# A change to a kernel

A Trainium2 kernel in Tile. Each change is traced through the code before it is run; then its result is given, and at the end why.

## The inputs

From the reference program:

~~~python
D_MODEL = 1024
BATCH = 1
SEQ = 2048
DEPTH = 1
CHUNK = 64
MEM_LEN = 256
EPS = 1e-6
NEG = -1e30
FOX_HEAD_DIM = 64
D_FOX = 3 * D_MODEL // 4
FOX_HEADS = D_FOX // FOX_HEAD_DIM
Q_BLOCK = 128
D_S5 = 3 * D_MODEL // 4
S5_GROUP = 16
S5_GROUPS = D_S5 // S5_GROUP
S5_STATE = 64
D_MEM = D_MODEL // 2
MEM_HEADS = 4
MEM_HEAD_DIM = D_MEM // MEM_HEADS
N_BRANCH = 3
IN_SIZES = (D_FOX, D_FOX, D_FOX, FOX_HEADS, D_FOX,
            D_S5, D_S5,
            D_MEM, D_MEM,
            N_BRANCH * D_MODEL)
N_IN = sum(IN_SIZES)
kernel_name = "hybrid_fox_s5_memory_gated_block"
~~~

The reference program's inputs, by name, type and shape:

~~~text
x: float32 [1, 2048, 1024]
mem: float32 [1, 256, 1024]
g_norm: float32 [1, 1024]
g_mem_norm: float32 [1, 1024]
g_final: float32 [1024]
w_in: float32 [1, 1024, 8716]
b_forget: float32 [1, 12]
b_merge: float32 [1, 3072]
w_mem_kv: float32 [1, 1024, 1024]
lam_re: float32 [1, 48, 64]
lam_im: float32 [1, 48, 64]
log_step: float32 [1, 48]
s5_b_re: float32 [1, 48, 64, 16]
s5_b_im: float32 [1, 48, 64, 16]
s5_c_re: float32 [1, 48, 16, 64]
s5_c_im: float32 [1, 48, 16, 64]
s5_d: float32 [1, 768]
w_glu: float32 [1, 768, 768]
b_glu: float32 [1, 768]
w_proj_fox: float32 [1, 768, 1024]
w_proj_s5: float32 [1, 768, 1024]
w_proj_mem: float32 [1, 512, 1024]
w_out: float32 [1, 1024, 1024]
~~~

## The kernel

This version passes the check below. Parts that the changes do not touch are left out, as marked.

~~~python
from contextlib import nullcontext
import concourse.bass as bass
import concourse.tile as tile
from concourse import mybir
F32 = mybir.dt.float32
F32R = mybir.dt.float32r
BF16 = mybir.dt.bfloat16
AF = mybir.ActivationFunctionType
ALU = mybir.AluOpType
AX = mybir.AxisListType
PSUM = bass.MemoryType.PSUM
D = 1024
L = 2048
NC = 4
CW = 512
KD = 8
ML = 256
DF = 768
H = 12
DH = 64
DM = 512
HM = 4
EPS = 1e-6
NEG = -1e30
TILES = [(n, i) for n, k in (("u", 6), ("v", 4), ("gs", 6), ("qm", 4), ("gm", 4), ("q", 6), ("k", 6), ("gf", 6), ("gl", 24))
         for i in range(k)]
NV = 268
COL0 = {"q": 0, "k": 768, "v": 1536, "fl": 2304, "gf": 2316, "u": 3084, "gs": 3852,
        "qm": 4620, "gm": 5132, "gl": 5644}
RATE = [1.7, 2.0, 4.0]
TB = 6
WARM = 40
GB = 5
PACE = 0.67
PSB = {"A": 2, "B": 3, "C": 2, "F": 1}
PS2 = {"A": 2, "B": 1, "C": 2, "F": 2, "M": 1}
def fl32(ap):
    return ap.bitcast(F32)
class Layer:
    def __init__(self, tc, ins, out):
        self.tc, self.nc, self.i, self.out = tc, tc.nc, ins, out
        self.nfa = 0
    def pool(self, name, bufs=1, space=None, side=None):
        kw = dict(name=name, bufs=bufs)
        if space is not None:
            kw["space"] = space
        if side is not None:
            kw["side"] = side
        cm = self.tc.tile_pool(**kw)
        p = cm.__enter__()
        return p, (lambda: cm.__exit__(None, None, None))
    def dram(self, name, shape, dt=F32):
        return self.tc.dram_tile(shape, dt, name=name)
    def setup(self):
        nc, i = self.nc, self.i
        self.const, self.close_const = self.pool("const", side="right")
        self.wp, self.close_wp = self.pool("wp", side="right")
        self.ps, self.close_ps = self.pool("ps", space=PSUM)
        c = self.const
        self.eps = c.tile([128, 1], F32, name="eps")
        nc.vector.memset(self.eps, EPS)
        warm = c.tile([128, 1], F32, name="warm")
        nc.scalar.activation(warm, self.eps, AF.Sqrt)
        self.ident = c.tile([128, 128], F32, name="ident")
        nc.scalar.dma_start(out=self.ident, in_=i["ident"])
        self.g1 = c.tile([128, KD], F32, name="g1")
        nc.scalar.dma_start(out=self.g1, in_=i["g_norm"])
        self.identb = c.tile([128, 128], BF16, name="identb")
        nc.vector.tensor_copy(self.identb, self.ident)
        pw = self.psC()
        for n in range(WARM):
            nc.tensor.matmul(pw[:, :128], self.identb, self.identb, start=True, stop=True)
        s = {}
        for n, sh, dt in (
            ("qh", [DF, L], F32), ("ql", [DF, L], F32), ("kh", [DF, L], F32), ("kl", [DF, L], F32),
            ("vs", [H, 128, 16, DH], F32), ("gf", [DF, L], F32), ("gs", [DF, L], F32),
            ("gl", [3 * D, L], F32), ("gm", [DM, L], F32), ("qmh", [DM, L], F32), ("qml", [DM, L], F32),
            ("u", [6, 8, 128, 256], F32), ("kd", [48, 16, 128], F32), ("yx", [DF, L], F32), ("yc", [6, 8, 128, 256], F32),
            ("ys", [DF, L], F32), ("ym", [DM, L], F32), ("mp", [D, CW], F32), ("mg", [D, L], F32),
            ("mkh", [128, HM, ML], F32), ("mkl", [128, HM, ML], F32),
            ("mvh", [128, 2, DM], F32), ("mvl", [128, 2, DM], F32),
        ):
            s[n] = self.dram("s_" + n, sh, dt)
        self.s = s
    def constants(self):
        nc, i, c = self.nc, self.i, self.const
        self.mask = c.tile([128, 128], F32, name="mask")
        nc.sync.dma_start(out=self.mask, in_=i["mask"])
        self.gmn = c.tile([128, KD], F32, name="gmn")
        nc.sync.dma_start(out=self.gmn, in_=i["g_mem_norm"])
        self.bm = c.tile([128, 24], F32, name="bm")
        nc.sync.dma_start(out=self.bm, in_=i["b_merge"])
        self.nf = c.tile([128, 16, H], F32, name="nf")
        self.bf = c.tile([H, 1], F32, name="bf")
        nc.sync.dma_start(out=self.bf, in_=i["b_forget"])
        self.bg = c.tile([128, 6], F32, name="bg")
# ... lines 97 to 99 left out
    def psum(self, tag):
        return self.ps.tile([128, 512], F32, tag=tag, name="ps" + tag, bufs=self.banks[tag])
    def psA(self):
        return self.psum("A")
    def psB(self):
        return self.psum("B")
    def psC(self):
        return self.psum("C")
    def psF(self):
        return self.psum("F")
    def psFA(self):
        self.nfa = 1 - self.nfa
        return self.psum("AF"[self.nfa])
    def load_w(self, src, shape, pool=None, bufs=2):
        raw = self.wp.tile([128, 4 * NV], F32, tag="wraw", name="wraw", bufs=2)
        k, m = shape
        n = k * m
        self.nc.sync.dma_start(out=raw[:, :n], in_=src)
        hi, lo = ((pool or self.wp).tile([128, n if bufs == 1 else 1024], F32R, tag=t, name=t, bufs=bufs) for t in ("whi", "wlo"))
        self.split(hi[:, :n], lo[:, :n], raw[:, :n])
        return (hi[:, :n].rearrange("p (k m) -> p k m", k=k), lo[:, :n].rearrange("p (k m) -> p k m", k=k))
    def mm3(self, out, a, b, first, last):
        self.te("matmul", out, a[0], b[0], start=first, stop=False)
        self.te("matmul", out, a[0], b[1], start=False, stop=False)
        self.te("matmul", out, a[1], b[0], start=False, stop=last)
    def te(self, op, *a, **k):
        f = getattr(self.nc.tensor, op)
        if not self.chain:
            return f(*a, **k)
        with self.tc.issue_after(self.pe.ins) if self.pe else nullcontext():
            self.pe = f(*a, **k)
    def rsqrt(self, p, out, ssq, n):
        nc = self.nc
        v = p.tile([128, n], F32, tag="nv", name="nv", bufs=2)
        t = p.tile([128, n], F32, tag="nt", name="nt", bufs=2)
        nc.vector.tensor_scalar(out=v, in0=ssq, scalar1=1.0 / D, scalar2=EPS, op0=ALU.mult, op1=ALU.add)
        nc.scalar.activation(t, v, AF.Sqrt)
        nc.vector.reciprocal(out, t)
        nc.vector.tensor_mul(t, out, out)
        nc.vector.tensor_mul(t, t, v)
        nc.vector.tensor_scalar(out=t, in0=t, scalar1=-0.5, scalar2=1.5, op0=ALU.mult, op1=ALU.add)
        nc.vector.tensor_mul(out, out, t)
    def norm_T(self, src, nt, g, hi, lo, p, xb, split=False):
        nc = self.nc
        ssq = p.tile([128, 4], F32, tag="ssq", name="ssq", bufs=2)
        rst = p.tile([128, 4], F32, tag="rst", name="rst", bufs=2)
        xs = []
        for t in range(nt):
            x = p.tile([128, D], F32, tag="x", name="x", bufs=xb)
            nc.sync.dma_start(out=x, in_=src[t * 128:(t + 1) * 128, :])
            j = p.tile([128, D], F32, tag="junk", name="junk", bufs=1)
            nc.scalar.activation(j, x, AF.Square, accum_out=ssq[:, t:t + 1])
            xs.append(x)
        self.rsqrt(p, rst[:, :nt], ssq[:, :nt], nt)
        for t in range(nt):
            if t % 2 and split:
                nc.scalar.activation(xs[t], xs[t], AF.Copy, scale=rst[:, t:t + 1])
            else:
                nc.vector.tensor_scalar(out=xs[t], in0=xs[t], scalar1=rst[:, t:t + 1], scalar2=None, op0=ALU.mult)
        for k in range(KD):
            ps = self.psB()
            for t in range(nt):
                nc.tensor.transpose(ps[:, t * 128:(t + 1) * 128], xs[t][:, k * 128:(k + 1) * 128], self.ident)
            w = nt * 128
            nc.scalar.activation(hi[:, k, :], ps[:, :w], AF.Copy, scale=g[:, k:k + 1])
            nc.vector.scalar_tensor_tensor(out=lo[:, k, :], in0=ps[:, :w], scalar=g[:, k:k + 1],
                                           in1=fl32(hi[:, k, :]), op0=ALU.mult, op1=ALU.subtract)
    def open_h(self):
        hB, self.close_hB = self.pool("hB", side="left")
        self.ev, self.close_ev = self.pool("ev", side="left")
        hA, self.close_hA = self.pool("hA", side="left")
        self.hT = [tuple((hA, hB)[c // 2].tile([128, KD, CW], F32R, name=f"h{n}{c}") for n in "hl") for c in range(NC)]
    def norm_x(self, p, c, h=None):
        hi, lo = self.hT[c]
        a, n = (0, CW) if h is None else (h * 256, 256)
        src = self.i["x"][c * CW + a:c * CW + a + n, :]
        self.norm_T(src, n // 128, self.g1, hi[:, :, a:a + n], lo[:, :, a:a + n], p, 7, h == 0)
    def evt(self, tag, dt):
        return self.ev.tile([128, CW], dt, tag=tag, name=tag, bufs=2)
    def proj_mm(self, ps, w, c, a=0, n=CW):
        hh, hl = self.hT[c]
        ts = slice(a, a + n)
        for k in range(KD):
            self.mm3(ps[:, ts], (w[0][:, k, :], w[1][:, k, :]), (hh[:, k, ts], hl[:, k, ts]), k == 0, k == KD - 1)
    def proj_chunk(self, kind, j, w, c, ps=None):
        nc, s = self.nc, self.s
        if ps is None:
            ps = self.psF() if c >= 2 and kind == "gl" else self.psFA()
            self.proj_mm(ps, w, c)
        r = slice(j * 128, (j + 1) * 128)
        cs = slice(c * CW, (c + 1) * CW)
        if kind in ("q", "k", "qm"):
            sc = 0.125 if kind == "q" else 1.0
            hi = self.evt("ehi", F32R)
            lo = self.evt("elo", F32R)
            nc.scalar.activation(hi, ps, AF.Copy, scale=sc)
            if kind == "q":
                nc.vector.scalar_tensor_tensor(out=lo, in0=ps, scalar=sc, in1=fl32(hi), op0=ALU.mult, op1=ALU.subtract)
            else:
                nc.vector.tensor_sub(lo, ps, fl32(hi))
            nc.sync.dma_start(out=s[kind + "h"][r, cs], in_=fl32(hi))
            nc.sync.dma_start(out=s[kind + "l"][r, cs], in_=fl32(lo))
        elif kind in ("gf", "gs", "gm"):
            o = self.evt("ehi", F32)
            nc.scalar.activation(o, ps, AF.Tanh, scale=0.5)
            nc.vector.scalar_tensor_tensor(out=o, in0=o, scalar=1.0, in1=ps, op0=ALU.add, op1=ALU.mult)
            nc.sync.dma_start(out=s[kind][r, cs], in_=o)
        elif kind == "gl":
            o = self.evt("ehi", F32)
            nc.scalar.activation(o, ps, AF.Tanh, bias=self.bm[:, j:j + 1], scale=0.5)
            nc.sync.dma_start(out=s[kind][r, cs], in_=o)
        elif kind == "u":
# ... lines 212 to 214 left out
    def w_tile(self, n, pool=None, bufs=2):
        kind = TILES[n][0]
        return self.load_w(self.i["w_in"][n], (4, 256) if kind == "v" else (8, 128), pool, bufs)
    def load_v(self, src, n, p):
        raw = self.wp.tile([128, 4 * NV], F32, tag="wraw", name="wraw", bufs=2)
        self.nc.sync.dma_start(out=raw[:, :4 * n], in_=src)
        w = [p.tile([128, 4 * NV], F32R, tag=t, name=t, bufs=3)[:, :4 * n] for t in ("vhi", "vlo")]
        self.split(w[0], w[1], raw[:, :4 * n])
        return tuple(x.rearrange("p (k m) -> p k m", k=4) for x in w)
    def proj_v(self, g, p):
# ... lines 225 to 229 left out
        for t in range(16):
# ... lines 231 to 237 left out
            o = self.ev.tile([128, 4, DH], F32, tag="ehi", name="ev_v", bufs=2)
            nc.scalar.copy(o, ps[:, :256].rearrange("p (h d) -> p h d", h=4))
            nc.sync.dma_start(out=s["vs"][g * 4:(g + 1) * 4, :, t, :].rearrange("h p d -> p h d"), in_=o)
            if g == 0:
                if t % 4 == 0:
                    zt = p.tile([128, 4, H], F32, tag="zt", name="zt", bufs=2)
# ... lines 244 to 251 left out
    def forget(self, p):
        nc, z = self.nc, self.fz
        e = p.tile([H, L], F32, name="fe")
        nc.vector.scalar_tensor_tensor(out=e, in0=z, scalar=-1.0, in1=z, op0=ALU.mult, op1=ALU.max)
        nc.scalar.activation(e, e, AF.Exp, scale=-1.0)
        nc.scalar.activation(e, e, AF.Ln, bias=1.0)
        nc.vector.scalar_tensor_tensor(out=z, in0=z, scalar=0.0, in1=e, op0=ALU.min, op1=ALU.subtract)
        one = p.tile([H, 1], F32, name="fo")
# ... lines 260 to 265 left out
    def proj_kv(self, p):
        nc, s = self.nc, self.s
        mh = p.tile([128, KD, ML], F32R, name="mh")
        ml = p.tile([128, KD, ML], F32R, name="ml")
        self.norm_T(self.i["mem"], 2, self.gmn, mh, ml, p, 2)
        for j in range(HM):
# ... lines 272 to 275 left out
            o = self.ev.tile([128, 2, ML], F32R, tag="ehi", name="ev_k", bufs=2)
# ... lines 277 to 297 left out
    def proj(self):
        p, close = self.pool("x", side="right")
        self.norm_x(p, 0, 0)
        self.constants()
        ws = [self.w_tile(0), self.w_tile(1), self.w_tile(2, p, 1)]
        pss = [self.psA(), self.psA(), self.psF()]
        npc = 0
        for h in range(2):
            if h:
                self.norm_x(p, 0, 1)
            for n in range(3):
                self.proj_mm(pss[n], ws[n], 0, h * 256, 256)
        for c in range(NC):
            if c:
                self.norm_x(p, c)
            for n in range(3):
                if c:
                    pss[n], npc = self.psum("CCAAF"[npc % 5]), npc + 1
                    self.proj_mm(pss[n], ws[n], c)
                self.proj_chunk(*TILES[n], ws[n], c, pss[n])
        close()
        def tiles(a, b):
            for n in range(a, b):
                w = self.w_tile(n)
                for c in range(2 if TILES[n][0] == "gl" else NC):
                    self.proj_chunk(*TILES[n], w, c)
                    yield
        p, close = self.pool("x2", side="right")
        kv = self.proj_kv(p)
        for a, b in ((3, 6), (10, 11)):
            for n, _ in enumerate(tiles(a, b)):
                if n % 2 == 0:
                    next(kv, None)
        for _ in kv:
            pass
        close()
        p, close = self.pool("x3", side="right")
        self.fz = p.tile([H, L], F32, name="fz")
        for g in range(3):
            self.proj_v(g, p)
            if g == 0:
                self.forget(p)
        close()
        def side():
            for gen, rate in ((self.gen_s5(), RATE[0]), (self.gen_glu(), RATE[1]), (self.gen_mem(), RATE[2])):
                for _ in gen:
                    yield 1.0 / rate
            self.open_fox()
            yield 1e9
        side = side()
        due = 0.0
        for _ in tiles(11, len(TILES)):
            due += 1.0
            while due > 0.0:
                due -= next(side, 1e9)
        for _ in side:
            pass
# ... lines 355 to 370 left out
    def s5_exp(self, p, out, x):
        v = self.nc.vector
        n, r, a = (p.tile([128, 24], F32, tag=f"e{q}", name=f"e{q}") for q in range(3))
        b = p.tile([128, 24], mybir.dt.int32, tag="e3", name="e3")
# ... lines 375 to 385 left out
    def s5_reduce(self, t, n):
        v = self.nc.vector
        v.tensor_scalar(out=n, in0=t, scalar1=0.15915494309189535, scalar2=12582912.0, op0=ALU.mult, op1=ALU.add)
        v.tensor_scalar(out=n, in0=n, scalar1=-12582912.0, scalar2=None, op0=ALU.add)
        for c in (6.28125, 2029.0 / 1048576.0, 3.0199159819e-7):
            v.scalar_tensor_tensor(out=t, in0=n, scalar=-c, in1=t, op0=ALU.mult, op1=ALU.add)
# ... lines 392 to 404 left out
        for _ in range(2):
# ... lines 406 to 408 left out
    def cmul(self, outr, outi, ar, ai, br, bi, t):
        v = self.nc.vector
        v.tensor_mul(outr, ar, br)
        v.tensor_mul(t, ai, bi)
        v.tensor_sub(outr, outr, t)
        v.tensor_mul(outi, ar, bi)
        v.tensor_mul(t, ai, br)
        v.tensor_add(outi, outi, t)
    def s5_prep(self, q, p):
        nc, v, i = self.nc, self.nc.vector, self.i
        N = 24
        t24 = lambda pool, n: pool.tile([128, N], F32, tag=n, name=n)
# ... lines 421 to 433 left out
        ang = p.tile([128, 9, N], F32, name="ang")
        an = p.tile([128, 9, N], F32, name="an")
        sn = self.wi = q.tile([128, 9, N], F32, name="sn")
        cs = self.wr = q.tile([128, 9, N], F32, name="cs")
# ... lines 438 to 442 left out
        pr = self.pr = q.tile([128, 9, N], F32, name="pr")
        pi = self.pi = q.tile([128, 9, N], F32, name="pi")
# ... lines 445 to 452 left out
        self.prr = q.tile([128, 8, N], F32, name="prr")
        self.pir = q.tile([128, 8, N], F32, name="pir")
# ... lines 455 to 471 left out
        br, bi, tb = (q.tile([128, 512], F32, tag=n, name="b" + n)[:, :N * 16].rearrange("p (n h) -> p n h", h=16)
# ... lines 473 to 475 left out
        self.bbr, self.bbi, self.cr, self.ci = (q.tile([128, N, 16], F32, name=n) for n in ("bbr", "bbi", "cr", "ci"))
# ... lines 477 to 480 left out
        self.dd = q.tile([16, 48, 16], F32, name="dd")
        nc.sync.dma_start(out=self.dd, in_=i["s5_d"].rearrange("o (g h) -> o g h", h=16).partition_broadcast(16))
        v.tensor_mul(self.dd, self.dd, self.ident[0:16, 0:16].unsqueeze(1).to_broadcast([16, 48, 16]))
        self.m3 = [q.tile([128, 2, 128], F32, name=f"m3{a}") for a in range(2)]
        for a in range(2):
            nc.vector.memset(self.m3[a], 0.0)
    def s5_pair(self, q, a):
        nc, v, s = self.nc, self.nc.vector, self.s
        sh = [128, 8, 16]
        t = lambda n, w, bufs=1: q.tile([128, w], F32, tag=n, name=n, bufs=bufs)
        u = q.tile([128, 2, 256], F32, tag="u", name="u", bufs=1)
# ... lines 492 to 498 left out
        ps = self.psB()
# ... lines 500 to 504 left out
        z = q.tile([128, 2, 144], F32, tag="z", name="z", bufs=1)
        bb = q.tile([128, 2, 16], F32, tag="bb", name="bb", bufs=1)
# ... lines 507 to 519 left out
        ps = self.psB()
        for g in range(2):
            last = nc.tensor.matmul(ps[0:16, g * 128:(g + 1) * 128], bb[:, g, :], z[:, g, 0:128], start=True, stop=True)
        kd = q.tile([16, 2, 128], F32, tag="kd", name="kd", bufs=1)
# ... lines 524 to 554 left out
        rb = self.rho[:, a:a + 1].to_broadcast([128, 256])
# ... lines 556 to 559 left out
        hs = q.tile([128, 2, 256], F32, tag="hs", name="hs", bufs=1)
# ... lines 561 to 568 left out
        for g in range(2):
            gs = slice(64 * g, 64 * g + 64)
            v.tensor_add(hs[64:128, g, 1:256], vi[gs, 0:255], x[gs, 0:255])
        yield
        py = self.psC()
        for g in range(2):
            o = py[:, g * 256:(g + 1) * 256]
            nc.tensor.matmul(o, m3[:, g, :], u[:, g, :], start=True, stop=False)
            nc.tensor.matmul(o, z[:, g, 16:144], hs[:, g, :], start=False, stop=True)
        y = q.tile([128, 2, 256], F32, tag="y", name="y", bufs=1)
        nc.scalar.copy(y, py.rearrange("p (g c) -> p g c", g=2))
        nc.sync.dma_start(out=pair("yc"), in_=y)
        yield
    def gen_s5(self):
        q, close = self.pool("s5", side="right")
        p, closep = self.pool("s5p", side="right")
        self.s5_prep(q, p)
        closep()
        yield
        for a in range(24):
            yield from self.s5_pair(q, a)
        close()
    def mem_scores(self, p, hd, j, b, P):
        nc = self.nc
        qh, ql, _ = hd
        sc = float(128 ** -0.5)
        qs = slice(b * 128, (b + 1) * 128)
        ps = self.psB()
        o = ps[:, :ML]
        self.mm3(o, (qh[:, qs], ql[:, qs]), (self.mk[0][:, j, :], self.mk[1][:, j, :]), True, True)
        nm, den, rd = (p.tile([128, 1], F32, tag=n, name=n, bufs=2) for n in ("mnm", "mden", "mrd"))
        nc.vector.reduce_max(nm, o, axis=AX.X, negate=True)
        nc.gpsimd.tensor_scalar(out=nm, in0=nm, scalar1=sc, scalar2=1.0, op0=ALU.mult, op1=ALU.mult)
        pr = p.tile([128, ML], F32, tag="mP", name="mP", bufs=4)
        nc.scalar.activation(pr, o, AF.Exp, bias=nm, scale=sc, accum_out=den)
        nc.vector.reciprocal(rd, den)
        nc.gpsimd.tensor_scalar(out=pr, in0=pr, scalar1=rd, scalar2=0.5, op0=ALU.mult, op1=ALU.mult)
        P.append(pr)
    def mem_pv(self, p, hd, j, G, P):
        nc, s = self.nc, self.s
        po = self.psC()
        cs = slice(G * 512, (G + 1) * 512)
        for kt in range(2):
            ps = self.psB()
            for b in range(4):
                nc.tensor.transpose(ps[:, b * 128:(b + 1) * 128], P[b][:, kt * 128:(kt + 1) * 128], self.ident)
            hi = p.tile([128, 512], F32R, tag="mhi", name="mhi", bufs=1)
            lo = p.tile([128, 512], F32R, tag="mlo", name="mlo", bufs=1)
            nc.scalar.copy(hi, ps)
            nc.vector.tensor_sub(lo, ps, fl32(hi))
            vs = slice(j * 128, (j + 1) * 128)
            self.mm3(po, (self.mv[0][:, kt, vs], self.mv[1][:, kt, vs]), (hi, lo), kt == 0, kt == 1)
            yield
        gm = hd[2]
        nc.vector.tensor_mul(gm, po, gm)
        nc.sync.dma_start(out=s["ym"][j * 128:(j + 1) * 128, cs], in_=gm)
        yield
    def gen_mem(self):
        nc, s = self.nc, self.s
        p, close = self.pool("mem", side="right")
        self.mk = [p.tile([128, HM, ML], F32R, name=f"mk{a}") for a in range(2)]
        self.mv = [p.tile([128, 2, DM], F32R, name=f"mv{a}") for a in range(2)]
        for t, n in zip(self.mk + self.mv, ("mkh", "mkl", "mvh", "mvl")):
            nc.sync.dma_start(out=fl32(t), in_=s[n])
        for j in range(HM):
            for G in range(4):
                r, cs = slice(j * 128, (j + 1) * 128), slice(G * 512, (G + 1) * 512)
                hd = [p.tile([128, 512], F32R if n != "gm" else F32, tag="m" + n, name="m" + n, bufs=2)
                      for n in ("qmh", "qml", "gm")]
                for t, n in zip(hd, ("qmh", "qml", "gm")):
                    nc.sync.dma_start(out=fl32(t) if n != "gm" else t, in_=s[n][r, cs])
                P = []
                for b in range(4):
                    self.mem_scores(p, hd, j, b, P)
                    yield
                yield from self.mem_pv(p, hd, j, G, P)
        close()
    def open_fox(self):
        self.fp, self.close_fp = self.pool("foxh", side="right")
        self.k0 = self.fox_load(0, NC - 1)
    def fox_load(self, h, c):
        nc, s, p = self.nc, self.s, self.fp
        n = 4 * (c + 1)
        r, cs = slice(h * DH, (h + 1) * DH), slice(c * CW, (c + 1) * CW)
        kk = p.tile([128, L], F32R, tag="kk", name="kk", bufs=2)
        q = [p.tile([128, CW], F32R, tag=t, name=t, bufs=2) for t in ("qh", "ql")]
        nc.sync.dma_start(out=fl32(kk[0:64, :n * 128]), in_=s["kh"][r, :n * 128])
        nc.sync.dma_start(out=fl32(kk[64:128, :n * 128]), in_=s["kl"][r, :n * 128])
        for t, m in zip(q, ("qh", "ql")):
            for a in range(2):
                nc.sync.dma_start(out=fl32(t[a * 64:(a + 1) * 64]), in_=s[m][r, cs])
        return kk, q
    def fox_score(self, p, u, kt):
        nc, h, c = self.nc, u["h"], u["c"]
        kk, q = u["ld"]
        if kt == 0:
            u["T"], u["mx"] = [], p.tile([128, CW], F32, tag="mx", name="mx", bufs=2)
        if kt % 4 == 0:
            u["T"].append(p.tile([128, 4, CW], F32, tag="T", name="T", bufs=TB))
        mx, t, bias = u["mx"], u["T"][-1][:, kt % 4, :], self.nf[:, kt, h:h + 1]
        j = kt - 4 * c
        a = max(j, 0) * 128
        w = min(a, 256)
        ps = self.psA()
        ks = slice(kt * 128, (kt + 1) * 128)
        self.te("matmul", ps[:, w:], kk[:, ks], q[0][:, w:], start=True, stop=False)
        self.te("matmul", ps[:, w:], kk[:, ks], q[1][:, w:], start=False, stop=True)
        nc.scalar.activation(t[:, a:], ps[:, a:], AF.Identity, bias=bias)
        if j >= 0:
            nc.gpsimd.tensor_add(t[:, a:a + 128], t[:, a:a + 128], self.mask)
            if kt:
                nc.vector.tensor_max(mx[:, a:], mx[:, a:], t[:, a:])
            else:
                nc.vector.tensor_copy(mx, t)
        elif kt:
            nc.vector.scalar_tensor_tensor(out=mx, in0=ps, scalar=bias, in1=mx, op0=ALU.add, op1=ALU.max)
        else:
            nc.vector.tensor_scalar(out=mx, in0=ps, scalar1=bias, scalar2=None, op0=ALU.add)
    def fox_max(self, p, u):
        pt = self.psB()
        for b in range(4):
            self.te("transpose", pt[:, b * 128:(b + 1) * 128], u["mx"][:, b * 128:(b + 1) * 128], self.ident)
        nm = p.tile([128, 4], F32, tag="nm", name="nm", bufs=2)
        self.nc.vector.reduce_max(nm, pt.rearrange("p (b k) -> p b k", b=4), axis=AX.X, negate=True)
        self.fox_wide(p, u, nm, 128)
    def fox_wide(self, p, u, x, n):
        u["x"] = p.tile([128, 4, 128], F32, tag="xb", name="xb", bufs=2)
        self.nc.scalar.activation(u["x"][:, :, :n], x.unsqueeze(2).to_broadcast([128, 4, n]), AF.Copy)
    def fox_rows(self, u, ps, n):
        for b in range(4):
            self.te("transpose", ps[:n, b * 128:(b + 1) * 128], u["x"][:, b, :n], self.ident)
        return ps
    def fox_exp(self, p, u, g, i):
        nc, c = self.nc, u["c"]
        tg = u["T"][g]
        if g == 0 and i == 0:
            u["acc"] = p.tile([128, CW], F32, tag="acc", name="acc", bufs=2)
        acc, m = u["acc"], u["m"]
        if g < c:
            t = tg[:, i:i + 2, :]
            nc.vector.tensor_add(t, m.unsqueeze(1).to_broadcast([128, 2, CW]), t)
            nc.scalar.activation(t, t, AF.Exp)
        for e in (i, i + 1):
            t, a = tg[:, e, :], 128 * e if g == c else 0
            if g == c:
                nc.vector.tensor_add(t[:, a:], m[:, a:], t[:, a:])
                nc.scalar.activation(t[:, a:], t[:, a:], AF.Exp)
            if g or e:
                nc.gpsimd.tensor_add(acc[:, a:], acc[:, a:], t[:, a:])
            else:
                nc.gpsimd.tensor_copy(acc, t)
    def fox_pv(self, u, g):
        c = u["c"]
        if g == 0:
            u["po"] = self.psC()
        for kt in range(4 * g, 4 * g + 4):
            t, a = u["T"][g][:, kt % 4, :], max(kt - 4 * c, 0) * 128
            o = u["po"][64 * (kt % 2):64 * (kt % 2) + 64, a:]
            self.te("matmul", o, u["v"][:, kt, :], t[:, a:], start=kt < 2, stop=kt >= 4 * c + 2)
    def fox_values(self, p, u):
        n = 4 * (u["c"] + 1)
        u["v"] = self.fp.tile([128, 16, DH], F32, tag="v", name="v", bufs=2)
        self.nc.sync.dma_start(out=u["v"][:, :n, :], in_=self.s["vs"][u["h"]][:, :n, :])
    def fox_den(self, p, u):
        nc, h, c = self.nc, u["h"], u["c"]
        u["gf"] = p.tile([DH, CW], F32, tag="gf", name="gf", bufs=2)
        nc.sync.dma_start(out=u["gf"], in_=self.s["gf"][h * DH:(h + 1) * DH, c * CW:(c + 1) * CW])
        pd = self.psB()
        for b in range(4):
            self.te("matmul", pd[:, b:b + 1], u["acc"][:, b * 128:(b + 1) * 128], self.ones, start=True, stop=True)
        rd = p.tile([128, 4], F32, tag="rd", name="rd", bufs=2)
        nc.vector.reciprocal(rd, pd[:, 0:4])
        self.fox_wide(p, u, rd, DH)
        o = u["o"] = p.tile([DH, CW], F32, tag="oo", name="oo", bufs=2)
        a = 128 if c == 0 else 0
        if a:
            nc.gpsimd.memset(o[:, 0:a], 0.0)
        nc.scalar.copy(o[:, a:], u["po"][64:128, a:])
        nc.vector.tensor_add(o, u["po"][0:64, :], o)
    def fox_end(self, p, u):
        nc, h, c = self.nc, u["h"], u["c"]
        rb = self.fox_rows(u, self.psB(), DH)
        gf, o = u["gf"], u["o"]
        nc.vector.scalar_tensor_tensor(out=gf, in0=rb[:DH, :], scalar=0.5, in1=gf, op0=ALU.mult, op1=ALU.mult)
        nc.gpsimd.tensor_mul(o, o, gf)
        nc.sync.dma_start(out=self.s["yx"][h * DH:(h + 1) * DH, c * CW:(c + 1) * CW], in_=o)
        self.done += 1
    def gen_fox(self):
        p, self.close_f = self.pool("fox", side="right")
        self.ones = p.tile([128, 1], F32, name="ones")
        self.nc.vector.memset(self.ones, 1.0)
        seq = [(h, c) for c in range(NC - 1, -1, -1) for h in range(H)]
        ld = {0: self.k0}
        due, slot = {}, 0
        def rows(u):
            u["m"] = self.fox_rows(u, self.psum("M"), 128)
        def run():
            for f in due.pop(slot, ()):
                f()
        for n, (h, c) in enumerate(seq):
            u = {"h": h, "c": c, "ld": ld.pop(n)}
            for kt in range(4 * (c + 1)):
                run()
                self.fox_score(p, u, kt)
                if kt == 1 and n + 1 < len(seq):
                    ld[n + 1] = self.fox_load(*seq[n + 1])
                slot += 1
                yield
            at = lambda d, f, *a: due.setdefault(slot - 1 + d, []).append(lambda: f(*a))
            at(1, self.fox_values, p, u)
            at(2, self.fox_max, p, u)
            at(4, rows, u)
            for g in range(c + 1):
                for i in range(2):
                    at(4 + 4 * g + 2 * i, self.fox_exp, p, u, g, 2 * i)
                at(9 + 4 * g, self.fox_pv, u, g)
            at(11 + 4 * c, self.fox_den, p, u)
            at(13 + 4 * c, self.fox_end, p, u)
        while due:
            run()
            slot += 1
            yield
    def gen_glu(self):
        nc, s = self.nc, self.s
        p, close = self.pool("glu", side="right")
        t = lambda n, dt=F32, bufs=2: p.tile([128, CW], dt, tag=n, name=n, bufs=bufs)
        for c in range(NC):
            cs = slice(c * CW, (c + 1) * CW)
            ys = []
            for k in range(6):
                y = t("gy")
                nc.sync.dma_start(out=y.rearrange("p (t c) -> p t c", t=8),
                                  in_=s["yc"][k].rearrange("t p c -> p t c")[:, :, c * 64:(c + 1) * 64])
                f = t("gf32")
                h, l = t(f"gh{k}", F32R, 1), t(f"gl{k}", F32R, 1)
                yn = y.rearrange("p (t c) -> p c t", t=8)
                fn = f.rearrange("p (c t) -> p c t", t=8)
                nc.scalar.activation(fn, yn, AF.Square)
                nc.vector.tensor_scalar(out=f, in0=f, scalar1=0.044715, scalar2=1.0, op0=ALU.mult, op1=ALU.add)
                nc.vector.tensor_mul(fn, fn, yn)
                nc.scalar.activation(f, f, AF.Tanh, scale=0.7978845608028654)
                nc.vector.scalar_tensor_tensor(out=fn, in0=fn, scalar=1.0, in1=yn, op0=ALU.add, op1=ALU.mult)
                self.split(h, l, f, 0.5)
                ys.append((h, l))
                yield
            for n in range(6):
                w = self.load_w(self.i["w_glu"][n], (6, 128))
                r = slice(n * 128, (n + 1) * 128)
                gs = t("gs")
                nc.sync.dma_start(out=gs, in_=s["gs"][r, cs])
                y = t("gt", F32, 1)
                nc.gpsimd.tensor_add(y, fl32(ys[n][0]), fl32(ys[n][1]))
                nc.vector.scalar_tensor_tensor(out=y, in0=y, scalar=0.25, in1=gs, op0=ALU.mult, op1=ALU.mult)
                ps = self.psC()
                for k in range(6):
                    self.mm3(ps, (w[0][:, k, :], w[1][:, k, :]), ys[k], k == 0, k == 5)
                nc.scalar.activation(gs, ps, AF.Tanh, bias=self.bg[:, n:n + 1], scale=0.5)
                nc.vector.scalar_tensor_tensor(out=gs, in0=gs, scalar=1.0, in1=y, op0=ALU.add, op1=ALU.mult)
                nc.sync.dma_start(out=s["ys"][r, cs], in_=gs)
                yield
        close()
    def split(self, hi, lo, x, sc=1.0):
        if self.hi_act:
            self.nc.scalar.activation(hi, x, AF.Copy, scale=sc)
        else:
            self.nc.gpsimd.tensor_scalar(out=hi, in0=x, scalar1=sc, scalar2=1.0, op0=ALU.mult, op1=ALU.mult)
        if sc == 1.0:
            self.nc.vector.tensor_sub(lo, x, fl32(hi))
        else:
            self.nc.vector.scalar_tensor_tensor(out=lo, in0=x, scalar=sc, in1=fl32(hi), op0=ALU.mult, op1=ALU.subtract)
    SRC = [("ys", k, 1) for k in range(6)] + [("ym", k, 2) for k in range(4)] + [("yx", k, 0) for k in range(6)]
    def merge_load(self, c, part, p, rp, bufs=2):
        for n, k, _ in part:
            raw = rp.tile([128, CW], F32, tag="yr", name="yr", bufs=bufs)
            self.nc.sync.dma_start(out=raw, in_=self.s[n][k * 128:(k + 1) * 128, c * CW:(c + 1) * CW])
            y = p.tile([128, 1024], F32R, tag="y", name="ymg", bufs=16)
            self.split(y[:, :CW], y[:, CW:], raw)
            self.ys[c].append((y[:, :CW], y[:, CW:]))
    def merge_gate(self, p, br, m, c, bufs=GB):
        t = p.tile([128, CW], F32, tag="g", name="g", bufs=bufs)
        self.nc.sync.dma_start(out=t, in_=self.s["gl"][br * D + m * 128:br * D + (m + 1) * 128, c * CW:(c + 1) * CW])
        return t
    def merge_ws(self, m, p):
        ws = [self.load_w(self.i["w_proj"][2 * m], (5, 128))]
        for src, k, t in ((self.i["w_proj"][2 * m + 1], 5, "b"), (self.i["w_proj_x"][m], 6, "x")):
            raw = p.tile([128, 768], F32, tag="raw", name="raw", bufs=2)[:, :k * 128]
            self.nc.sync.dma_start(out=raw, in_=src)
            hi, lo = (p.tile([128, k * 128], F32R, tag=n + t, name=n + t, bufs=2) for n in ("hi", "lo"))
            self.split(hi, lo, raw)
            ws.append(tuple(x.rearrange("p (k m) -> p k m", k=k) for x in (hi, lo)))
        return ws
    def gen_merge0(self):
        nc, s, p = self.nc, self.s, None
        slabs = [(c, m, a) for c in (3, 2) for b in ((0, 1), (2,)) for m in range(KD) for a in b]
        ws, it = {}, iter(slabs)
        def load():
            e = next(it, None)
            if e:
                src, k = (self.i["w_proj_x"][e[1]], 6) if e[2] == 2 else (self.i["w_proj"][2 * e[1] + e[2]], 5)
                ws[e] = self.load_w(src, (k, 128))
        load()
# ... lines 870 to 873 left out
        for _ in range(8):
            yield
        for c in (3, 2):
            ys, last = self.ys[c], None
            for part, brs in ((0, ((1, range(6)), (2, range(6, 10)))), (1, ((0, range(10, 16)),))):
                nxt = [] if c == 3 and part == 0 else self.SRC[10:] if part == 0 else self.SRC[:10]
                nc_ = c if part == 0 else c - 1
                if part == 0 and c == 2:
                    while self.done < 2 * H:
                        yield
                for m in range(KD):
                    ms = slice(m * 128, (m + 1) * 128)
                    g = []
                    for br, ks in brs:
                        t = self.merge_gate(p, br, m, c, 2)
                        ps = self.psF()
                        for kk in ks:
# ... lines 891 to 894 left out
                            if kk in (4, 9, 15):
                                load()
                            if kk % 2 and kk != ks[-1]:
                                yield
                        nc.vector.scalar_tensor_tensor(out=t, in0=t, scalar=1.0, in1=ps, op0=ALU.add, op1=ALU.mult)
                        g.append(t)
                        yield
                    if part:
                        t = p.tile([128, CW], F32, tag="yr", name="yr", bufs=2)
                        nc.sync.dma_start(out=t, in_=s["mp"][ms, :])
                        g.append(t)
                    nc.gpsimd.tensor_add(g[0], g[0], g[1])
                    nc.sync.dma_start(out=s["mg"][ms, c * CW:(c + 1) * CW] if part else s["mp"][ms, :], in_=g[0])
                    e = len(nxt)
                    self.merge_load(nc_, nxt[m * e // 8:(m + 1) * e // 8], p, p)
    def merge_out(self):
# ... lines 911 to 914 left out
        self.merge_load(1, self.SRC[10:], yq, pm)
        last = None
        def store():
            if last:
                nc.sync.dma_start(out=s["mg"][last[0], last[1]], in_=last[2])
        for c in (1, 0):
            ys = self.ys[c]
            for m in range(KD):
# ... lines 923 to 929 left out
                for br in (1, 2, 0):
                    t = g[br] = self.merge_gate(pm, br, m, c, 6)
                    nc.vector.scalar_tensor_tensor(out=t, in0=t, scalar=1.0, in1=ps[br], op0=ALU.add, op1=ALU.mult)
                nc.gpsimd.tensor_add(g[1], g[1], g[2])
                nc.gpsimd.tensor_add(g[1], g[0], g[1])
                store()
                last = slice(m * 128, (m + 1) * 128), slice(c * CW, (c + 1) * CW), g[1]
                if c and m < KD - 1:
                    for e in self.SRC[m * 16 // 7:(m + 1) * 16 // 7]:
                        self.merge_load(c - 1, [e], yp if e[0] == "yx" else yq, pm)
                elif m < KD - 1:
                    if m == 0:
                        wo, nw = {}, 0
                    for _ in range((8 * (m + 1)) // 7 - (8 * m) // 7):
                        n, q = nw // 4, nw % 4
                        raw = self.wp.tile([128, 4 * NV], F32, tag="wraw", name="wraw", bufs=2)
                        nc.sync.dma_start(out=raw[:, :1024], in_=i["w_out"][nw])
                        for a in range(2):
                            w = (yp if 2 * nw + a < 10 else yq).tile([128, 1024], F32R, tag="y", name="wo", bufs=16)
# ... lines 949 to 952 left out
        close_m()
        po, close_o = self.pool("mro", side="right")
        gfin = po.tile([128, D], F32, name="gfin")
        nc.sync.dma_start(out=gfin, in_=i["g_final"].partition_broadcast(128))
        for t in [c * 4 + q for c in range(NC - 1, -1, -1) for q in range(4)]:
            m_c = self.wp.tile([128, 4 * NV], F32, tag="wraw", name="mt", bufs=2)[:, :1024].rearrange("p (k n) -> p k n", k=KD)
            nc.sync.dma_start(out=m_c, in_=s["mg"].rearrange("(k p) n -> p k n", p=128)[:, :, t * 128:(t + 1) * 128])
            hi = self.wp.tile([128, KD, 128], F32R, tag="whi", name="whi", bufs=2)
            lo = self.wp.tile([128, KD, 128], F32R, tag="wlo", name="wlo", bufs=2)
            self.split(hi, lo, m_c)
            x = po.tile([128, D], F32, tag="x", name="xo", bufs=3)
            nc.sync.dma_start(out=x, in_=i["x"][t * 128:(t + 1) * 128, :])
            j = po.tile([128, D], F32, tag="j", name="jo", bufs=2)
            ssq, r = (po.tile([128, 2], F32, tag=q, name=q, bufs=2) for q in ("ssq", "rs"))
# ... lines 967 to 973 left out
            nc.vector.tensor_add(ssq[:, 0:1], ssq[:, 0:1], ssq[:, 1:2])
            self.rsqrt(po, r[:, 0:1], ssq[:, 0:1], 1)
            for n in range(2):
                ns = slice(n * 512, (n + 1) * 512)
                nc.vector.scalar_tensor_tensor(out=j[:, ns], in0=x[:, ns], scalar=r[:, 0:1], in1=gfin[:, ns],
                                               op0=ALU.mult, op1=ALU.mult)
                nc.sync.dma_start(out=self.out[t * 128:(t + 1) * 128, ns], in_=j[:, ns])
        close_o()
        close()
        self.close_yp()
    def run(self):
        self.banks = PSB
        self.chain = self.hi_act = False
        self.pe, self.done = None, 0
        self.setup()
        self.open_h()
        self.proj()
        self.close_hA()
        self.close_ps()
        self.banks = PS2
        self.ps, self.close_ps = self.pool("ps2", space=PSUM)
        self.chain = True
        fox = self.gen_fox()
        def fill():
            yield from self.gen_gl()
            self.close_ev()
            self.close_hB()
            self.yp, self.close_yp = self.pool("yp", side="left")
            yield from self.gen_merge0()
        fill = fill()
        due = 0.0
        for _ in fox:
            due += PACE
            while due >= 1.0:
                due -= 1.0
                next(fill, None)
        self.hi_act = True
        for _ in fill:
            pass
        self.chain = False
        self.close_f()
        self.close_fp()
        self.merge_out()
        self.close_ps()
        self.close_wp()
        self.close_const()
def host_arrays(x, mem, g_norm, g_mem_norm, g_final, w_in, b_forget, b_merge, w_mem_kv,
# ... lines 1021 to 1023 left out
    a = {}
    f = lambda v: np.ascontiguousarray(np.asarray(v))
    cols = lambda v: f(np.asarray(v).reshape(-1, 128).T)
    a["x"], a["mem"] = f(x[0]), f(mem[0])
    a["g_norm"], a["g_mem_norm"] = cols(g_norm[0]), cols(g_mem_norm[0])
    a["g_final"] = f(g_final).reshape(1, D)
    W = np.asarray(w_in[0])
    def wt(m):
        kk = m.shape[0] // 128
        return np.ascontiguousarray(m.reshape(kk, 128, m.shape[1]).transpose(1, 0, 2)).reshape(128, -1)
    hg = lambda n: np.arange(n).reshape(-1, 8, 16).transpose(0, 2, 1).reshape(-1)
    tiles = []
    for kind, j in TILES:
        c0 = COL0[kind]
        if kind == "v":
            m = W[(j % 2) * 512:(j % 2 + 1) * 512, c0 + (j // 2 + 1) * 256:c0 + (j // 2 + 2) * 256]
        else:
            m = W[:, c0 + j * 128:c0 + (j + 1) * 128]
            if kind in ("u", "gs"):
                m = m[:, hg(128)]
        tiles.append(wt(m))
    a["w_in"] = np.stack(tiles)
    vf = np.concatenate([W[:, COL0["v"]:COL0["v"] + 256], W[:, COL0["fl"]:COL0["fl"] + H]], 1)
    a["w_v0"] = np.stack([wt(vf[j * 512:(j + 1) * 512]) for j in range(2)])
    K = np.asarray(w_mem_kv[0])
    a["w_kv"] = np.stack([wt(K[:, j * 128:(j + 1) * 128]) for j in range(4)]
                         + [wt(K[j * 256:(j + 1) * 256, DM:]) for j in range(4)])
    G = np.asarray(w_glu[0])[hg(DF)][:, hg(DF)]
    a["w_glu"] = np.stack([wt(G[:, j * 128:(j + 1) * 128]) for j in range(6)])
    P = np.concatenate([np.asarray(w_proj_s5[0])[hg(DF)], np.asarray(w_proj_mem[0]), np.asarray(w_proj_fox[0])], 0)
    a["w_proj"] = np.stack([wt(P[b * 640:(b + 1) * 640, m * 128:(m + 1) * 128]) for m in range(8) for b in range(2)])
    a["w_proj_x"] = np.stack([wt(P[1280:, m * 128:(m + 1) * 128]) for m in range(8)])
    O = np.asarray(w_out[0])
    a["w_out"] = np.stack([wt(O[q * 256:(q + 1) * 256, n * 512:(n + 1) * 512]) for n in range(2) for q in range(4)])
    a["b_forget"] = f(b_forget[0]).reshape(H, 1)
    a["b_merge"], a["b_glu"] = cols(b_merge[0]), cols(np.asarray(b_glu[0])[hg(DF)])
    pl = lambda v: f(np.asarray(v).reshape(24, 128).T)
    a["lam_re"], a["lam_im"] = pl(lam_re[0]), pl(lam_im[0])
    a["log_step"] = pl(np.repeat(np.asarray(log_step[0]), 64))
# ... lines 1063 to 1066 left out
    a["ident"] = np.eye(128, dtype=np.float32)
    a["mask"] = np.where(np.arange(128)[:, None] <= np.arange(128)[None, :], 0.0, NEG).astype(np.float32)
    return a
def kernel(**inputs):
    import concourse.bacc as _bacc
# ... lines 1072 to 1076 left out
    ins = {n: nc.dram_tensor("in_" + n, a.shape, mybir.dt.from_np(a.dtype), kind="ExternalInput").ap()
           for n, a in arrays.items()}
    out = nc.dram_tensor("out_0", (L, D), F32, kind="ExternalOutput").ap()
# ... lines 1080 to 1084 left out
~~~

## The check

Each version is built for the chip and then run in the instruction-level simulator with its race detector on. The run must end, and the outputs must be finite and agree with the reference within bounds. A version can fail by a data race, a semaphore race, a deadlock, NaN or inf, wrong values, a read of memory that it has not written, or a refusal by the build. The simulator fills memory that was never written with NaN and refuses most reads of bytes that still belong to an earlier tile. Tile gives a tile its slot at its first write; tiles of one tag take their slots in the order in which the code first writes them, while other ready work may be reordered; a deadlock over slots is found when the kernel is built.

## Change 1, to the kernel above

~~~diff
--- before.py
+++ after.py
@@ -123,11 +123,14 @@
         self.te("matmul", out, a[0], b[1], start=False, stop=False)
         self.te("matmul", out, a[1], b[0], start=False, stop=last)
     def te(self, op, *a, **k):
-        f = getattr(self.nc.tensor, op)
+        return self.ch("tensor", op, *a, **k)
+    def ch(self, eng, op, *a, **k):
+        f = getattr(getattr(self.nc, eng), op)
         if not self.chain:
             return f(*a, **k)
-        with self.tc.issue_after(self.pe.ins) if self.pe else nullcontext():
-            self.pe = f(*a, **k)
+        last = self.last.get(eng)
+        with self.tc.issue_after(last.ins) if last else nullcontext():
+            self.last[eng] = f(*a, **k)
     def rsqrt(self, p, out, ssq, n):
         nc = self.nc
         v = p.tile([128, n], F32, tag="nv", name="nv", bufs=2)
@@ -659,7 +662,7 @@
                 nc.sync.dma_start(out=fl32(t[a * 64:(a + 1) * 64]), in_=s[m][r, cs])
         return kk, q
     def fox_score(self, p, u, kt):
-        nc, h, c = self.nc, u["h"], u["c"]
+        h, c = u["h"], u["c"]
         kk, q = u["ld"]
         if kt == 0:
             u["T"], u["mx"] = [], p.tile([128, CW], F32, tag="mx", name="mx", bufs=2)
@@ -673,50 +676,55 @@
         ks = slice(kt * 128, (kt + 1) * 128)
         self.te("matmul", ps[:, w:], kk[:, ks], q[0][:, w:], start=True, stop=False)
         self.te("matmul", ps[:, w:], kk[:, ks], q[1][:, w:], start=False, stop=True)
-        nc.scalar.activation(t[:, a:], ps[:, a:], AF.Identity, bias=bias)
+        self.ch("scalar", "activation", t[:, a:], ps[:, a:], AF.Identity, bias=bias)
         if j >= 0:
-            nc.gpsimd.tensor_add(t[:, a:a + 128], t[:, a:a + 128], self.mask)
+            self.ch("gpsimd", "tensor_add", t[:, a:a + 128], t[:, a:a + 128], self.mask)
             if kt:
-                nc.vector.tensor_max(mx[:, a:], mx[:, a:], t[:, a:])
+                self.ch("vector", "tensor_max", mx[:, a:], mx[:, a:], t[:, a:])
             else:
-                nc.vector.tensor_copy(mx, t)
+                self.ch("vector", "tensor_copy", mx, t)
         elif kt:
-            nc.vector.scalar_tensor_tensor(out=mx, in0=ps, scalar=bias, in1=mx, op0=ALU.add, op1=ALU.max)
+            self.ch("vector", "scalar_tensor_tensor", out=mx, in0=ps, scalar=bias, in1=mx, op0=ALU.add, op1=ALU.max)
         else:
-            nc.vector.tensor_scalar(out=mx, in0=ps, scalar1=bias, scalar2=None, op0=ALU.add)
+            self.ch("vector", "tensor_scalar", out=mx, in0=ps, scalar1=bias, scalar2=None, op0=ALU.add)
     def fox_max(self, p, u):
         pt = self.psB()
         for b in range(4):
             self.te("transpose", pt[:, b * 128:(b + 1) * 128], u["mx"][:, b * 128:(b + 1) * 128], self.ident)
         nm = p.tile([128, 4], F32, tag="nm", name="nm", bufs=2)
-        self.nc.vector.reduce_max(nm, pt.rearrange("p (b k) -> p b k", b=4), axis=AX.X, negate=True)
-        self.fox_wide(p, u, nm, 128)
-    def fox_wide(self, p, u, x, n):
+        self.ch("vector", "reduce_max", nm, pt.rearrange("p (b k) -> p b k", b=4), axis=AX.X, negate=True)
+        u["n"] = nm
+    def fox_wide(self, p, u, n):
+        x = u["n"]
         u["x"] = p.tile([128, 4, 128], F32, tag="xb", name="xb", bufs=2)
-        self.nc.scalar.activation(u["x"][:, :, :n], x.unsqueeze(2).to_broadcast([128, 4, n]), AF.Copy)
+        self.ch("scalar", "activation", u["x"][:, :, :n], x.unsqueeze(2).to_broadcast([128, 4, n]), AF.Copy)
     def fox_rows(self, u, ps, n):
         for b in range(4):
             self.te("transpose", ps[:n, b * 128:(b + 1) * 128], u["x"][:, b, :n], self.ident)
         return ps
+    def fox_sub(self, u, g, i):
+        tg, m = u["T"][g], u["m"]
+        if g < u["c"]:
+            t = tg[:, i:i + 2, :]
+            self.ch("vector", "tensor_add", t, m.unsqueeze(1).to_broadcast([128, 2, CW]), t)
+        else:
+            for e in (i, i + 1):
+                self.ch("vector", "tensor_add", tg[:, e, 128 * e:], m[:, 128 * e:], tg[:, e, 128 * e:])
     def fox_exp(self, p, u, g, i):
-        nc, c = self.nc, u["c"]
-        tg = u["T"][g]
+        c, tg = u["c"], u["T"][g]
         if g == 0 and i == 0:
             u["acc"] = p.tile([128, CW], F32, tag="acc", name="acc", bufs=2)
-        acc, m = u["acc"], u["m"]
+        acc = u["acc"]
         if g < c:
-            t = tg[:, i:i + 2, :]
-            nc.vector.tensor_add(t, m.unsqueeze(1).to_broadcast([128, 2, CW]), t)
-            nc.scalar.activation(t, t, AF.Exp)
+            self.ch("scalar", "activation", tg[:, i:i + 2, :], tg[:, i:i + 2, :], AF.Exp)
         for e in (i, i + 1):
             t, a = tg[:, e, :], 128 * e if g == c else 0
             if g == c:
-                nc.vector.tensor_add(t[:, a:], m[:, a:], t[:, a:])
-                nc.scalar.activation(t[:, a:], t[:, a:], AF.Exp)
+                self.ch("scalar", "activation", t[:, a:], t[:, a:], AF.Exp)
             if g or e:
-                nc.gpsimd.tensor_add(acc[:, a:], acc[:, a:], t[:, a:])
+                self.ch("gpsimd", "tensor_add", acc[:, a:], acc[:, a:], t[:, a:])
             else:
-                nc.gpsimd.tensor_copy(acc, t)
+                self.ch("gpsimd", "tensor_copy", acc, t)
     def fox_pv(self, u, g):
         c = u["c"]
         if g == 0:
@@ -737,20 +745,23 @@
         for b in range(4):
             self.te("matmul", pd[:, b:b + 1], u["acc"][:, b * 128:(b + 1) * 128], self.ones, start=True, stop=True)
         rd = p.tile([128, 4], F32, tag="rd", name="rd", bufs=2)
-        nc.vector.reciprocal(rd, pd[:, 0:4])
-        self.fox_wide(p, u, rd, DH)
+        self.ch("vector", "reciprocal", rd, pd[:, 0:4])
+        u["n"] = rd
+    def fox_out(self, p, u):
+        c = u["c"]
+        self.fox_wide(p, u, DH)
         o = u["o"] = p.tile([DH, CW], F32, tag="oo", name="oo", bufs=2)
         a = 128 if c == 0 else 0
         if a:
-            nc.gpsimd.memset(o[:, 0:a], 0.0)
-        nc.scalar.copy(o[:, a:], u["po"][64:128, a:])
-        nc.vector.tensor_add(o, u["po"][0:64, :], o)
+            self.ch("gpsimd", "memset", o[:, 0:a], 0.0)
+        self.ch("scalar", "copy", o[:, a:], u["po"][64:128, a:])
+        self.ch("vector", "tensor_add", o, u["po"][0:64, :], o)
     def fox_end(self, p, u):
         nc, h, c = self.nc, u["h"], u["c"]
         rb = self.fox_rows(u, self.psB(), DH)
         gf, o = u["gf"], u["o"]
-        nc.vector.scalar_tensor_tensor(out=gf, in0=rb[:DH, :], scalar=0.5, in1=gf, op0=ALU.mult, op1=ALU.mult)
-        nc.gpsimd.tensor_mul(o, o, gf)
+        self.ch("vector", "scalar_tensor_tensor", out=gf, in0=rb[:DH, :], scalar=0.5, in1=gf, op0=ALU.mult, op1=ALU.mult)
+        self.ch("gpsimd", "tensor_mul", o, o, gf)
         nc.sync.dma_start(out=self.s["yx"][h * DH:(h + 1) * DH, c * CW:(c + 1) * CW], in_=o)
         self.done += 1
     def gen_fox(self):
@@ -762,30 +773,35 @@
         due, slot = {}, 0
         def rows(u):
             u["m"] = self.fox_rows(u, self.psum("M"), 128)
-        def run():
-            for f in due.pop(slot, ()):
+        def run(order):
+            for f in due.pop((slot, order), ()):
                 f()
         for n, (h, c) in enumerate(seq):
             u = {"h": h, "c": c, "ld": ld.pop(n)}
             for kt in range(4 * (c + 1)):
-                run()
+                run(0)
                 self.fox_score(p, u, kt)
+                run(1)
                 if kt == 1 and n + 1 < len(seq):
                     ld[n + 1] = self.fox_load(*seq[n + 1])
                 slot += 1
                 yield
-            at = lambda d, f, *a: due.setdefault(slot - 1 + d, []).append(lambda: f(*a))
-            at(1, self.fox_values, p, u)
-            at(2, self.fox_max, p, u)
-            at(4, rows, u)
+            at = lambda d, o, f, *a: due.setdefault((slot - 1 + d, o), []).append(lambda: f(*a))
+            at(1, 1, self.fox_values, p, u)
+            at(2, 1, self.fox_max, p, u)
+            at(3, 1, self.fox_wide, p, u, 128)
+            at(4, 0, rows, u)
             for g in range(c + 1):
                 for i in range(2):
-                    at(4 + 4 * g + 2 * i, self.fox_exp, p, u, g, 2 * i)
-                at(9 + 4 * g, self.fox_pv, u, g)
-            at(11 + 4 * c, self.fox_den, p, u)
-            at(13 + 4 * c, self.fox_end, p, u)
+                    at(4 + 4 * g + 2 * i, 1, self.fox_sub, u, g, 2 * i)
+                    at(5 + 4 * g + 2 * i, 1, self.fox_exp, p, u, g, 2 * i)
+                at(9 + 4 * g, 0, self.fox_pv, u, g)
+            at(11 + 4 * c, 1, self.fox_den, p, u)
+            at(12 + 4 * c, 1, self.fox_out, p, u)
+            at(13 + 4 * c, 1, self.fox_end, p, u)
         while due:
-            run()
+            run(0)
+            run(1)
             slot += 1
             yield
     def gen_glu(self):
@@ -984,7 +1000,7 @@
     def run(self):
         self.banks = PSB
         self.chain = self.hi_act = False
-        self.pe, self.done = None, 0
+        self.last, self.done = {}, 0
         self.setup()
         self.open_h()
         self.proj()
~~~

### Trace

1. Hunks in order.
- `te`/`ch`: chaining, formerly on TensorE only, becomes per-engine through `self.last[eng]`.
- `fox_score`: its ScalarE, GpSimd and VectorE operations enter their chains; tags `T`, `mx`, PSUM `A`.
- `fox_max`, `fox_wide`: the wide copy is split off, with `u["n"]` holding the [128, 4] tile; tags `nm`, `xb`, PSUM `B`.
- `fox_sub`, `fox_exp`: the subtraction (reads PSUM `M`) is split from the exponential; tags `T`, `acc`.
- `fox_den`, `fox_out`, `fox_end`: the denominator is split in two; tags `rd`, `xb`, `oo`, PSUM `B` and `C`.
- `gen_fox`: `run(order)` runs before and after the score, with keys `(slot, order)`; new distances.
- `run`: `self.last` replaces `self.pe`.

2. `ch`. `self.last = {}` is set in `run` before `setup`, so the name exists. With `chain` True, each call traced on an engine gets an edge to the previous `ch` call on that engine. `issue_after` is such an ordering edge. Callers ignore the return value, so the missing return in the chained path costs nothing. Program order is therefore binding for four engines inside the fox part. An edge always points back to an earlier call, so a cycle can arise only where a slot is awaited whose last reader is traced later. Each tag needs that check.

3. Timing. Let E be the slot at which a unit's score loop ends. `at(d, o, ...)` uses key `(E - 1 + d, o)`. So `fox_max` is at E+1, the first `fox_wide` at E+2, `rows` at E+3 order 0. `fox_sub` is at E+3+4g+2i order 1, `fox_exp` one slot later, `fox_pv(g)` at E+8+4g order 0. `fox_den` is at E+10+4c, `fox_out` at E+11+4c, `fox_end` at E+12+4c. Keys start at E, which has not yet been popped, and the final loop runs both orders, so nothing is lost.

4. Data under new names. `u["n"]` is `nm` at E+1 and is read at E+2; it becomes `rd` at E+10+4c and is read in `fox_out`. `u["m"]` is set at order 0 of E+3 and first read at order 1 of that slot. `u["x"]` is set by `fox_wide` before either `fox_rows`. `u["acc"]` is created in `fox_exp` at g=0, i=0. Every read has its writer under that name.

5. Operand legality. GpSimd gets only `T`, `acc`, `o`, `gf` and the mask, all in SBUF; the Trainium skill's PSUM page bars it from PSUM. `fox_sub` adds PSUM `m` and SBUF `t` on VectorE, one PSUM input. `fox_out` reads `po` together with SBUF `o`. These operands are legal.

6. `T`, six buffers. Tiles are first written one per four slots. A c=3 unit's group g is written at S+4g, and its last reader, `fox_pv`, runs at S+16+8+4g = S+24+4g order 0. The sixth tile after it is first written in that same slot by `fox_score`, after `run(0)`. The reader comes first in program order. Smaller c releases earlier: +20, +16, +12. Tag `T` holds.

7. `xb`, two buffers. For the last c=1 unit P and first c=0 unit Q0 both `fox_out` calls fall at P's E+15. The preceding wide tile, written at E+14, is read by `rows` at E+15 order 0, before them. P and Q0 are read at E+16, and the next wide comes at E+18. No later reader is awaited here.

8. PSUM `M`: `PS2` gives one bank. Its first write is the transposes in `rows` at E+3 order 0; its last reader is `fox_sub` with g=c, i=1 at E+5+4c order 1. For two consecutive c=3 units the next `rows` is at E+16+3 = E+19, and the last reader is at E+17. That order is good, so the first twelve heads pass.

9. `M` at the change of c: does the next `rows` still follow the last reader? `seq` goes from (3, 11) to (2, 0), which has 12 slots, so E' = E+12. The new `rows` is at E'+3 = E+15 order 0. The old unit's `fox_sub(g=3, i=0)` is at E+3+12 = E+15 order 1, and i=1 is at E+17 order 1. Both readers of the only bank are traced after the transposes that need it.

10. In the kernel before the change, the i=0 add was traced before `rows` in the same slot, and the i=1 add two slots later. The latter's VectorE add was unchained; its inputs `m` and `T` were ready, so VectorE could do it ahead. Now the add is `self.ch("vector", "tensor_add", ...)`, so the freedom depends on what stands before it on VectorE.

11. Between them, at slot E+15, `fox_score` runs after `run(0)`. The unit is (2, 1), with kt=3, j = 3-8 < 0. It issues two `te` matmuls into `A`, then `self.ch("vector", "scalar_tensor_tensor", out=mx, in0=ps, ...)`. Its matmuls are chained on TensorE behind the `rows` transposes. Its VectorE operation needs those matmuls. `fox_sub(g=3, i=0)` is chained on VectorE behind that operation.

12. The cycle is closed:
- `rows` of (2, 0) waits for the bank `M` of (3, 11);
- that release waits for `fox_sub` of (3, 11) at E+15 and E+17;
- this waits in the VectorE chain for the `mx` update of slot E+15;
- that needs the score matmul of slot E+15;
- that waits in the TensorE chain for `rows`.

No reordering among the chained instructions is permitted on either engine, and no other `M` bank exists. Everything before E+15 can finish without helping.

13. Remaining places.
- PSUM `C`, two banks: a unit holds `po` from E+8 to E+11+4c. At c=1 to c=0, P and Q0 both end at E+15, and the third `po` starts at E+16; it holds.
- PSUM `B` is written and consumed within each call, also where P and Q0 collide.
- `acc` at c=1 to c=0: Q1's first write is at E+12, while P's `fox_den` reads at E+14. That is a second inversion, much later; whether it also closes a cycle need not be settled.
- The body of `gen_gl` and parts of `gen_merge0` are left out. Unseen fill work cannot supply the missing `M` release.

14. Weighing. The `M` cycle holds on every schedule the chains allow and is reached at the first drop of c, from 3 to 2. The `acc` inversion lies behind it. Values and operands otherwise look consistent, so no earlier kind of failure is in view. The forecast is a deadlock over the single `M` slot, to be found when the kernel is built.

Verdict before the run: it deadlocks (chance of passing: 4 in 100).

### Result

The version deadlocked.

~~~text
DeadlockException: Deadlock detected!
Tile v_17712 (needed by I-17713, InstDMACopy from kernel.py::739) is waiting for a slot of tag 'v' (without tag= or offset=, a tile's tag is its name) of pool 'foxh' (bufs=2); all of that tag's slots are held by v_17262, v_17479.
Tile kk_17735 (needed by I-17738, InstDMACopy from kernel.py::658) is waiting for a slot of tag 'kk' (without tag= or offset=, a tile's tag is its name) of pool 'foxh' (bufs=2); all of that tag's slots are held by kk_17285, kk_17501.
Tile qh_17736 (needed by I-17740, InstDMACopy from kernel.py::662) is waiting for a slot of tag 'qh' (without tag= or offset=, a tile's tag is its name) of pool 'foxh' (bufs=2); all of that tag's slots are held by qh_17286, qh_17502.
Tile ql_17737 (needed by I-17742, InstDMACopy from kernel.py::662) is waiting for a slot of tag 'ql' (without tag= or offset=, a tile's tag is its name) of pool 'foxh' (bufs=2); all of that tag's slots are held by ql_17287, ql_17503.
Tile whi_17803 (needed by I-17805, InstTensorScalarPtr from kernel.py::850) is waiting for a slot of tag 'whi' (without tag= or offset=, a tile's tag is its name) of pool 'wp' (bufs=2); all of that tag's slots are held by whi_17359, whi_17574.
Tile gf_18037 (needed by I-18038, InstDMACopy from kernel.py::743) is waiting for a slot of tag 'gf' (without tag= or offset=, a tile's tag is its name) of pool 'fox' (bufs=2); all of that tag's slots are held by gf_17655, gf_17818.
Tile wraw_18239 (needed by I-18240, InstDMACopy from kernel.py::117) is waiting for a slot of tag 'wraw' (without tag= or offset=, a tile's tag is its name) of pool 'wp' (bufs=2); all of that tag's slots are held by wraw_17801, wraw_18020.
Tile psM_17526 (needed by I-17527, InstMatmult from kernel.py::133) is waiting for a slot of tag 'M' of pool 'ps2' (bufs=1); all of that tag's slots are held by psM_17311.
If the tiles on a line above must be live at the same time, raise bufs= for their tag or give some of them another tag.
[cut]
~~~

## Trying a fix

Steps 9 to 12 found it: `psM_17526`, needed by `I-17527` from line 133, waits for `psM_17311`, the only bank of tag `M`; the message is cut. Four score-free slots per drop of `c` put each `rows` after the bank's last `fox_sub`, and mend step 13's `acc` inversion.

~~~diff
--- before.py
+++ after.py
@@ -778,4 +778,10 @@
                 f()
         for n, (h, c) in enumerate(seq):
+            if n and c < seq[n - 1][1]:
+                for _ in range(4):
+                    run(0)
+                    run(1)
+                    slot += 1
+                    yield
             u = {"h": h, "c": c, "ld": ld.pop(n)}
             for kt in range(4 * (c + 1)):
~~~

After a drop, `rows` falls at E+4c+7, behind the last `fox_sub` at E+4c+5. At c=1 to c=0 the third `acc` starts at E+16, behind `fox_den` at E+14, and the third `v` at E+12 follows `fox_pv` there by order. `T`, `xb` and tag `C` only gain room, and no bytes are added. The risk left is twelve extra yields moving the partly unseen fill, and the first chained `memset` at c=0. Chance of passing: 89 in 100.

The patched version passed the check.

The run confirms that the build now gets past the wait on `M` and that values, races and the first chained `memset` at c=0 pass the check; the patched version was not run on a chip. The patch cures the fault for the check and keeps all the new chains. It gives up the overlap of scores with the older unit's work for four slots at each of three drops. No run tested the `acc` inversion alone.

## Why change 1 failed

A slot of a tag can be awaited safely only if, for at least one of the tiles that hold the tag's slots, the first write that waits does not stand, through forced issue order and data dependencies, before that tile's last read. The rule comes from the code: `ch` adds the edges and `PS2` gives the one bank. The message confirms the slot wait; that it arises at the first drop of c is likely, since no heads are printed. Before the change, only TensorE was chained, so a late VectorE add could still run ahead and free the bank.

On a chip. The build stops while the instructions are being ordered, so no program exists and nothing reaches a chip.

The trace in hindsight. The forecast of a deadlock was right. Steps 9 to 12 decided it, and they hold.

Step 13's second inversion, on `acc`, recounts correctly: Q1 first writes at E+12, before P's `fox_den` at E+14. Whether it closes a cycle by itself was not run. The patched version does not have it, since the four slots without scores at that drop move Q1's write to E+16. No deciding step rested on left-out lines.

To carry over. When per-engine issue order is newly forced on a software-pipelined loop, compare, at each change of trip length, the traced slot of a tile's first write with that of the last reader of the tile whose buffer it takes, for any number of buffers. Where the write is traced first, follow the chains and the data: it deadlocks if they make that reader wait for the write and no other buffer of the tag can come free.
